# A change to a kernel

A Trainium2 kernel in Tile for eight cores. Each change is traced through the code before it is run; then its result is given, and at the end why.

## The inputs

From the reference program:

~~~python
D_MODEL = 2048
BATCH = 1
SEQ = 256
DEPTH = 1
HEAD_DIM = 128
N_HEADS = D_MODEL // HEAD_DIM
N_HEADS_SB = N_HEADS // 2
N_HEADS_DIL = N_HEADS - N_HEADS_SB
D_SB = N_HEADS_SB * HEAD_DIM
D_DIL = N_HEADS_DIL * HEAD_DIM
QKV_WIDTH = 3 * (D_SB + D_DIL)
DILATED_BRANCHES = ((128, 1), (512, 4), (2048, 16))
QUERY_BLOCK = 128
D_FF = 5504
CONV_WIDTH = 3
ROPE_THETA = 10000.0
RMS_EPS = 1e-6
kernel_name = 'hybrid_stickbreaking_dilated_convffn_layer'
_drawn_inputs = setup_float32
def setup_float32(seed: int = 0) -> dict:
    key = jax.random.key(0)
    ks = jax.random.split(key, 16)
    f32 = jnp.float32
    def gain(k, n):
        return 1.0 + 0.05 * jax.random.normal(k, (DEPTH, n), f32)
    return {
        'x': jax.random.normal(ks[0], (BATCH, SEQ, D_MODEL), f32),
        'pre_mix_gain': gain(ks[1], D_MODEL),
        'post_mix_gain': gain(ks[2], D_MODEL),
        'pre_ffn_gain': gain(ks[3], D_MODEL),
        'post_ffn_gain': gain(ks[4], D_MODEL),
        'w_in': jax.random.normal(ks[5], (DEPTH, D_MODEL, QKV_WIDTH), f32) * D_MODEL ** -0.5,
        'sb_out_gain': gain(ks[6], D_SB),
        'dil_out_gain': gain(ks[7], D_DIL),
        'w_out': jax.random.normal(ks[8], (DEPTH, D_SB + D_DIL, D_MODEL), f32) * (D_SB + D_DIL) ** -0.5,
        'w_up': jax.random.normal(ks[9], (DEPTH, D_MODEL, 2 * D_FF), f32) * D_MODEL ** -0.5,
        'conv_w': jax.random.normal(ks[10], (DEPTH, CONV_WIDTH, 2 * D_FF), f32) * CONV_WIDTH ** -0.5,
        'conv_b': 0.02 * jax.random.normal(ks[11], (DEPTH, 2 * D_FF), f32),
        'w_down': jax.random.normal(ks[12], (DEPTH, D_FF, D_MODEL), f32) * D_FF ** -0.5,
    }
def setup_float32(seed=0):
    import zlib
    import numpy as np
    out = dict(_drawn_inputs(seed))
    spreads = {}
    factors = {'conv_b': 3.435}
    for name, (base, spread) in spreads.items():
        noise = np.random.default_rng([zlib.crc32(name.encode()), seed]).standard_normal(out[name].shape)
        drawn = base * np.exp(spread * noise) if base else spread * noise
        out[name] = __import__('jax').numpy.asarray(drawn.astype(out[name].dtype))
    for name, factor in factors.items():
        out[name] = (out[name] * factor).astype(out[name].dtype)
    return out
def setup_inputs():
    return {k: jnp.asarray(v).astype(jnp.bfloat16) for k, v in setup_float32(0).items()}
~~~

## The kernel

This version passes the check below.

~~~python
import math
import numpy as np
import concourse.bass as bass
from concourse import mybir
BF = mybir.dt.bfloat16
F32 = mybir.dt.float32
I32 = mybir.dt.int32
ACT = mybir.ActivationFunctionType
ALU = mybir.AluOpType
AX = mybir.AxisListType
D = 2048
FF = 5504
FL = FF // 8
EPS = 1e-6
NEG = -1e30
CORES = ("core_a", "core_b", "hbm")
def input_shard_spec():
    return {
        "w_out": (None, None, CORES),
        "w_down": (None, None, CORES),
    }
def _bf16(a):
    import ml_dtypes
    return np.asarray(a, dtype=np.float32).astype(ml_dtypes.bfloat16)
def _constants():
    i = np.arange(128)
    kk, qq = i[:, None], i[None, :]
    def dil_count(d):
        ok = d >= 0
        return (ok & (d <= 128)).astype(int) + (ok & (d % 4 == 0)) + (ok & (d % 16 == 0))
    hi = np.zeros((2, 128, 2, 128), np.float32)
    lo = np.zeros((2, 128, 2, 128), np.float32)
    for b, d in enumerate([qq + 128 - kk, qq - kk]):
        hi[0, :, b] = np.where(d > 0, 0.0, NEG)
        c = dil_count(d)
        lg = np.where(c > 0, np.log(np.maximum(c, 1)), NEG).astype(np.float32)
        h = _bf16(lg).astype(np.float32)
        hi[1, :, b] = h
        lo[1, :, b] = np.where(c > 0, lg - h, 0.0)
    tri = np.where(kk >= qq, -1.0, 0.0)
    ones = np.ones((128, 1), np.float32)
    inv = 10000.0 ** (-np.arange(0, 128, 2, dtype=np.float32) / np.float32(128))
    ang = np.arange(256, dtype=np.float32)[None, :] * inv.astype(np.float32)[:, None]
    cos = np.concatenate([np.cos(ang), np.cos(ang)], 0)
    sin = np.concatenate([np.sin(ang), np.sin(ang)], 0)
    rot = np.zeros((128, 128), np.float32)
    for d in range(64):
        rot[d + 64, d] = -1.0
        rot[d, d + 64] = 1.0
    s = 128.0 ** -0.25
    per = []
    for t in range(2):
        sb, dl = float(t == 0), float(t == 1)
        per.append(np.concatenate([
            (cos if t else np.ones_like(cos)) * s, (sin if t else np.zeros_like(sin)) * s, rot, ones * sb, ones * dl,
            hi[t].reshape(128, 256), lo[t].reshape(128, 256), tri * sb,
        ], 1))
    per = np.stack([per[r // 4] for r in range(8)])
    return _bf16(per), _bf16(np.eye(128))
def kernel(tc, ins, outs):
    nc = tc.nc
    out = outs[0]
    per_np, eye_np = _constants()
    per_d = nc.inline_tensor(per_np, name="per_core_tables")
    eye_d = nc.inline_tensor(eye_np, name="eye_table")
    WP = per_np.shape[2]
    sp, dve, act, pe, pool = nc.sync, nc.vector, nc.scalar, nc.tensor, nc.gpsimd
    from contextlib import ExitStack
    with ExitStack() as st:
        sb = st.enter_context(tc.sbuf_pool(name="sb", bufs=1))
        ps = st.enter_context(tc.psum_pool(name="ps", bufs=1))
        def T(shape, dt, name, tag=None):
            return sb.tile(shape, dt, name=name, **({"tag": tag} if tag else {}))
        def PS(shape, dt, name, bank):
            return ps.tile(shape, dt, name=name, tag=f"bank{bank}")
        HV = range(2)
        og = [T([128, 2, 8, 128], BF, f"og{h}") for h in HV]
        mg = [T([128, 8, 256], BF, f"mg{h}") for h in HV]
        sg1 = [T([8, 128], F32, f"sga{h}") for h in HV]
        sg2 = [T([8, 256], F32, f"sgb{h}") for h in HV]
        yg = [[T([128, 8, 256], BF, f"yg{h}{p}") for p in range(3)] for h in HV]
        fg = [T([128, 8, 256], BF, f"fg{h}") for h in HV]
        tg = [T([128, 8, 2], F32, f"tg{h}") for h in HV]
        xg = [b[:].rearrange("p i r t -> p (i r t)").rearrange("p (r c) -> p r c", r=8) for b in og]
        shared_bufs = og + mg + sg1 + sg2 + yg[0] + yg[1] + fg + tg
        cc = st.enter_context(tc.collective(
            replica_groups=[list(range(8))], shared_outs=[b[:] for b in shared_bufs], sems=len(shared_bufs) + 6))
        sems = iter(cc.sems)
        def gather(dst, mine, rows=False):
            dst = dst[:]
            s = next(sems)
            inc = cc.remote_dma_broadcast_einops(dst, mine, remote_sem=s,
                                                 repeat="R p f -> S (R p) f" if rows else "R p f -> S p R f")
            trigger = cc.last_trigger
            cc.wait_inc(s, inc, acquire=[dst])
            return trigger
        eye = T([128, 128], BF, "eye")
        rowsA = T([40, 128], BF, "rowsA")
        act.dma_start(out=eye[:], in_=eye_d[:, :])
        act.dma_start(out=rowsA[0:16, :], in_=ins["pre_mix_gain"].rearrange("o (k p) -> (o k) p", p=128))
        act.dma_start(out=rowsA[16:32, :], in_=ins["pre_ffn_gain"].rearrange("o (k p) -> (o k) p", p=128))
        act.preload_act_table_set("natural_log_exp_and_others")
        x = ins["x"][0]
        xs = T([128, 2, 2048], BF, "xs", tag="xs")
        for c in range(4):
            sp.dma_start(out=xs[:, :, c * 512:(c + 1) * 512], in_=x.rearrange("(h p) c -> p h c", p=128)[:, :, c * 512:(c + 1) * 512])
        pid = sp.partition_id()
        c256 = pid * 256
        w_in = ins["w_in"][0].rearrange("(k p) c -> p k c", p=128)
        woff = (pid % 4) * 256 + (pid // 4) * 3072
        hoff = (pid % 4) * 256
        win = [T([128, 4, 3, 256], BF, f"win{k}", tag=f"w{k}") for k in range(4)]
        def load_win(kc, g):
            return sp.dma_start(out=win[kc][:, :, g, :], in_=w_in[:, kc * 4:kc * 4 + 4, bass.ds(woff + g * 1024, 256)])
        tab = T([128, WP], BF, "tab")
        per_r = per_d[bass.ds(pid, 1), :, :].rearrange("o p w -> (o p) w")
        for kc in range(4):
            for g in range(2):
                load_win(kc, g)
        sp.dma_start(out=tab[:, 0:642], in_=per_r[:, 0:642])
        load_win(0, 2)
        sp.dma_start(out=tab[:, 642:], in_=per_r[:, 642:])
        bulk = [load_win(kc, 2) for kc in range(1, 4)]
        for row, name, off in ((32, "post_mix_gain", c256), (34, "pre_ffn_gain", c256), (36, "sb_out_gain", hoff), (38, "dil_out_gain", hoff)):
            sp.dma_start(out=rowsA[row:row + 2, :], in_=ins[name][:, bass.ds(off, 256)].rearrange("o (k p) -> (o k) p", p=128))
        xo = T([128, 2, 256], BF, "xo")
        bulk.append(sp.dma_start(out=xo[:], in_=x.rearrange("(h p) c -> p h c", p=128)[:, :, bass.ds(c256, 256)]))
        def sync_after(i, j, why):
            tc.add_manual_dep(i.ins, j.ins.name, mybir.DependencyInfo(mybir.DependencyClass.Sync, mybir.DependencyReason.DATA), reason=why)
        def paced(depth=5, **kw):
            i = sp.dma_start(**kw)
            if len(bulk) >= depth:
                sync_after(i, bulk[-depth], "pace bulk loads")
            bulk.append(i)
            return i
        wo = T([128, 16, 256], BF, "wo", tag="xs")
        w_o = ins["w_out"][0].rearrange("(k p) c -> p k c", p=128)
        for i in range(4):
            paced(out=wo[:, i * 4:i * 4 + 4], in_=w_o[:, i * 4:i * 4 + 4])
        g3b = T([128, 256], BF, "g3b")
        sp.dma_start(out=g3b[:], in_=ins["post_ffn_gain"][:, bass.ds(c256, 256)].to_broadcast([128, 256]))
        rowsB = T([8, FL], BF, "rowsB")
        cw, cb = ins["conv_w"][0], ins["conv_b"]
        fo = pid * FL
        for g in range(2):
            o = fo + g * FF
            sp.dma_start(out=rowsB[g * 4:g * 4 + 3, :], in_=cw[:, bass.ds(o, FL)])
            sp.dma_start(out=rowsB[g * 4 + 3:g * 4 + 4, :], in_=cb[:, bass.ds(o, FL)])
        w_up = ins["w_up"][0].rearrange("(k p) c -> p k c", p=128)
        wuA = [T([128, 8, 752], BF, f"wuA{i}") for i in range(2)]
        wuB = [T([128, 8, 624], BF, f"wuB{i}") for i in range(2)]
        w_up_loads = []
        for grp in (((wuA, 0, 0, 0, 320), (wuB, 0, 1, 0, 256)), ((wuB, 256, 0, 320, 688),), ((wuA, 320, 1, 256, 688),)):
            for i in range(2):
                for dst, o, g, a, b in grp:
                    for k0 in range(0, 8, 2):
                        w_up_loads.append(paced(out=dst[i][:, k0:k0 + 2, o:o + b - a], in_=w_up[:, i * 8 + k0:i * 8 + k0 + 2, bass.ds(fo + g * FF + a, b - a)]))
        wdt = [T([128, 12, 256], BF, f"wd{i}", tag=f"w{i}") for i in range(4)]
        w_dn = ins["w_down"][0].rearrange("(r f) c -> f r c", r=8)
        tiles = [(0, 128), (128, 256), (320, 448), (448, 576), (576, 688), (256, 320)]
        for j in range(6):
            a, b = tiles[j]
            for r in range(0, 8, 4):
                i, e = divmod(j * 8 + r, 12)
                paced(depth=2, out=wdt[i][0:b - a, e:e + 4, :], in_=w_dn[a:b, r:r + 4])
        def wup(k, g, j):
            a, b = tiles[j]
            if j == 5:
                return wuA[k // 8][:, k % 8, 256:384]
            if g == 0:
                return wuA[k // 8][:, k % 8, a:b] if b <= 320 else wuB[k // 8][:, k % 8, a - 64:b - 64]
            return wuB[k // 8][:, k % 8, a:b] if b <= 256 else wuA[k // 8][:, k % 8, a + 64:b + 64]
        cosT, sinT, rotm, flags = tab[:, 0:256], tab[:, 256:512], tab[:, 512:640], tab[:, 640:642]
        m_hi, m_lo, tri = tab[:, 642:898], tab[:, 898:1154], tab[:, 1154:1282]
        E = mybir.EngineType
        st.enter_context(tc.manual_schedule(engines={E.PE, E.DVE, E.Activation, E.Pool}))
        warm = T([128, 512], BF, "warm")
        dve.memset(warm[:], 0.0)
        eyef = T([128, 128], F32, "eyef")
        ones256 = T([128, 256], BF, "ones256")
        pool.memset(ones256[:], 1.0)
        epsc = T([128, 1], F32, "epsc")
        pool.memset(epsc[:], EPS)
        onesm = T([128, 128], BF, "onesm")
        pool.memset(onesm[:], 1.0 / 128.0)
        ones8 = T([8, 128], F32, "ones8")
        pool.memset(ones8[:], 1.0)
        usA = [T([128, 2, 130], F32, f"usA{j}") for j in range(6)]
        for j in range(6):
            pool.memset(usA[j][:, :, 0:2], 0.0)
        ys = [[T([128, 2, 128], BF, f"ys{h}{p}") for p in range(3)] for h in HV]
        for h in HV:
            pool.memset(ys[h][2][:], 0.0)
        pool.tensor_copy(eyef[:], eye[:])
        def keep_warm(n, bank):
            w = PS([128, 512], F32, "wps", bank)
            for _ in range(n):
                pe.matmul(w[:], lhsT=warm[:, 0:128], rhs=warm[:], start=True, stop=True)
        keep_warm(7, 3)
        gA = T([128, 40], F32, "gA")
        hT = T([128, 16, 256], BF, "hT", tag="hT")
        x2T = T([128, 16, 256], BF, "x2T", tag="x2T")
        sxp = T([128, 2, 4], F32, "sxp")
        junk = T([128, 512], BF, "junk")
        qk = [PS([128, 4, 128], F32, f"qk{h}", h) for h in HV]
        ptx = []
        def x2_chunk(q):
            for kk in range(4):
                k = q * 4 + kk
                if q < 2:
                    act.activation(x2T[:, k, :], ptx[q][:, kk, :], ACT.Copy, scale=gA[:, 16 + k:17 + k])
                else:
                    dve.tensor_scalar(out=x2T[:, k, :], in0=ptx[q][:, kk, :], scalar1=gA[:, 16 + k:17 + k], scalar2=None, op0=ALU.mult)
        for q in range(4):
            ptx.append(PS([128, 4, 256], BF, f"ptx{q}", 4 + q))
            for h in HV:
                for kk in range(4):
                    k = q * 4 + kk
                    pe.transpose(ptx[q][:, kk, h * 128:(h + 1) * 128], xs[:, h, k * 128:(k + 1) * 128], eye[:])
            if q == 0:
                pt = PS([128, 32], BF, "ptA", 2)
                pe.transpose(pt[:], rowsA[0:32, :], eye[0:32, 0:32])
                dve.tensor_copy(gA[:, 0:32], pt[:])
            for h in HV:
                act.activation(junk[:], xs[:, h, q * 512:(q + 1) * 512], ACT.Square, accum_out=sxp[:, h, q:q + 1])
            for kk in range(4):
                k = q * 4 + kk
                dve.tensor_scalar(out=hT[:, k, :], in0=ptx[q][:, kk, :], scalar1=gA[:, k:k + 1], scalar2=None, op0=ALU.mult)
        x2_chunk(0)
        def qk_mm(h, ks):
            for k in ks:
                for n in range(4):
                    i, g = divmod(n, 2)
                    pe.matmul(qk[h][:, n, :], lhsT=win[k // 4][:, k % 4, g, i * 128:(i + 1) * 128], rhs=hT[:, k, h * 128:(h + 1) * 128],
                              start=(k == 0 and n == 0), stop=(k == 15 and n == 3))
        def v_mm(h, ks):
            for k in ks:
                pe.matmul(vp[h][:], lhsT=hT[:, k, h * 128:(h + 1) * 128], rhs=win[k // 4][:, k % 4, 2, :],
                          start=(k == 0), stop=(k == 15))
        sx = T([128, 2], F32, "sx")
        x2_chunk(2)
        dve.reduce_sum(out=sx[:], in_=sxp[:], axis=AX.X)
        def rsqrt_mean(dst, src, tmp):
            act.activation(tmp, src, ACT.Ln, scale=1.0 / D, bias=epsc[:])
            return act.activation(dst, tmp, ACT.Exp, scale=-0.5)
        sxb = T([128, 256], F32, "sxb")
        r0b = T([128, 256], BF, "r0b")
        cosr = T([128, 256], BF, "cosr")
        sinr = T([128, 256], BF, "sinr")
        f32t = T([128, 256], F32, "f32t")
        keep_warm(3, 3)
        qk_mm(0, range(0, 4))
        qk_mm(1, range(0, 2))
        qk_mm(0, range(4, 8))
        qk_mm(1, range(2, 4))
        qk_mm(0, range(8, 12))
        x2_chunk(1)
        spx = PS([128, 256], F32, "spx", 3)
        for h in HV:
            pe.matmul(spx[:, h * 128:(h + 1) * 128], lhsT=sx[:, h:h + 1].to_broadcast([128, 128]), rhs=eyef[:], start=True, stop=True)
        rsqrt_mean(r0b[:], spx[:], f32t[:])
        r0 = T([128, 2], F32, "r0")
        r0t = T([128, 2], F32, "r0t")
        qk_mm(0, range(12, 16))
        def each(name, shape, dt, tag=None):
            return [T(shape, dt, f"{name}{h}", tag=tag and f"{tag}{h}") for h in HV]
        q0, t1, t2 = each("q0_", [128, 4, 128], BF, "gl"), each("t1_", [128, 4, 128], BF, "ta"), each("t2_", [128, 4, 128], BF, "tb")
        qr = [T([128, 4, 128], BF, f"qr{h}") for h in HV]
        za, spl, P = ([T([128, 2, 1 + h, 128], dt, f"{n}{h}", tag=f"{n}{h}") for h in HV] for n, dt in (("za", F32), ("spl", BF), ("P", BF)))
        mx, dg, sq = each("mx", [128, 2], F32), each("dgm", [128, 2, 128], BF), each("sq", [128, 2, 2, 128], BF)
        d2, oT, vs = each("d2_", [128, 2, 128], F32), each("oT", [128, 2, 128], BF), each("vs", [128, 256], BF)
        TS = [slice(h * 128, (h + 1) * 128) for h in HV]
        isf = T([128, 2], F32, "isf")
        nall, ndil, dones, sones = (T([128, 128], BF, n) for n in ("nall", "ndil", "dones", "sones"))
        def bc(ap, n, at=1):
            shape = list(ap.shape)
            shape.insert(at, n)
            return ap.unsqueeze(at).to_broadcast(shape)
        def rope_a(h):
            act.activation(q0[h][:], qk[h][:], ACT.Copy)
            dve.tensor_tensor(out=t1[h][:], in0=q0[h][:], in1=bc(cosr[:, TS[h]], 4), op=ALU.mult)
        def rope_b(h, bank):
            rp = PS([128, 4, 128], F32, f"rp{h}", bank)
            pe.matmul(rp[:], lhsT=rotm, rhs=q0[h][:], start=True, stop=True)
            dve.tensor_tensor(out=t2[h][:], in0=rp[:], in1=bc(sinr[:, TS[h]], 4), op=ALU.mult)
            dve.tensor_tensor(out=qr[h][:], in0=t1[h][:], in1=t2[h][:], op=ALU.add)
        def scores(name, h, last, bank):
            t = PS([128, 2, 1 + h, 128], F32, f"{name}{h}", bank)
            a = 0 if h else 128
            for n, m in enumerate((m_hi, m_lo)):
                pe.matmul(t[:].rearrange("p i b q -> p i (b q)"), lhsT=eye[:], rhs=bc(m[:, a:256], 2), start=(n == 0), stop=False)
            for i in HV:
                for b in range(1 + h):
                    pe.matmul(t[:, i, b, :], lhsT=qr[b][:, 2 * i + 1, :], rhs=qr[h][:, 2 * i, :], start=False, stop=(last and i == 1 and b == h))
            return t
        def sp_a(h, z):
            dve.tensor_scalar(out=za[h][:].bitcast(I32), in0=z[:].bitcast(I32), scalar1=0x7fffffff, scalar2=None, op0=ALU.bitwise_and)
            act.activation(za[h][:], za[h][:], ACT.Exp, scale=-1.0)
            act.activation(za[h][:], za[h][:], ACT.Ln, bias=1.0)
        def sp_b(h, z):
            dve.scalar_tensor_tensor(out=spl[h][:], in0=z[:], scalar=0.0, in1=za[h][:], op0=ALU.max, op1=ALU.add)
        def row_max(h, bank):
            t = PS([128, 2, 128 * (1 + h)], F32, f"zq{h}", bank)
            for b in range(1 + h):
                m = m_hi[:, 0:128] if b < h else m_hi[:, 128:256]
                pe.matmul(t[:, :, b * 128:(b + 1) * 128], lhsT=m, rhs=bc(eye[:], 2), start=(b == 0), stop=False)
            for i in HV:
                for b in range(1 + h):
                    pe.matmul(t[:, i, b * 128:(b + 1) * 128], lhsT=qr[h][:, 2 * i, :], rhs=qr[b][:, 2 * i + 1, :], start=False, stop=(i == 1 and b == h))
            return t
        def max_dg(h, t):
            dve.reduce_max(out=mx[h][:], in_=t[:], axis=AX.X)
            for i in HV:
                dve.tensor_scalar(out=dg[h][:, i, :], in0=eye[:], scalar1=mx[h][:, i:i + 1], scalar2=None, op0=ALU.mult)
        def probs(h, z2):
            pe.matmul(z2[:], lhsT=ndil[:], rhs=bc(dg[h][:], 1 + h, 2), start=False, stop=False)
            if h:
                pe.matmul(z2[:, :, 0, :], lhsT=nall[:], rhs=spl[h][:, :, 1, :], start=False, stop=False)
            pe.matmul(z2[:], lhsT=tri, rhs=spl[h][:], start=False, stop=True)
            act.activation(P[h][:], z2[:], ACT.Exp)
        def heads_a(h, bank):
            n = PS([128, 2, 2, 128], F32, f"nd{h}", bank)
            for i in HV:
                for b in range(1 + h):
                    pe.matmul(n[:, 0, i, :], lhsT=vs[b][:, i * 128:(i + 1) * 128], rhs=P[h][:, i, b, :], start=(b == 0), stop=(b == h))
            pe.matmul(n[:, 1], lhsT=sones[:], rhs=ones256[:], start=True, stop=False)
            for b in range(1 + h):
                pe.matmul(n[:, 1], lhsT=dones[:], rhs=P[h][:, :, b, :], start=False, stop=(b == h))
            act.activation(sq[h][:, 0], n[:, 0], ACT.Square)
            act.activation(sq[h][:, 1], n[:, 1], ACT.Square, scale=math.sqrt(EPS))
            return n
        def heads_b(h, n, bank):
            ss = PS([128, 2, 128], F32, f"ss{h}", bank)
            for a in range(2):
                pe.matmul(ss[:], lhsT=onesm[:], rhs=sq[h][:, a], start=(a == 0), stop=(a == 1))
            act.activation(d2[h][:], ss[:], ACT.Ln)
            act.activation(d2[h][:], d2[h][:], ACT.Exp, scale=-0.5)
        def heads_c(h, n):
            for i in HV:
                dve.scalar_tensor_tensor(out=oT[h][:, i, :], in0=n[:, 0, i, :], scalar=hg[:, i:i + 1], in1=d2[h][:, i, :], op0=ALU.mult, op1=ALU.mult)
                gather(og[h][:, i], oT[h][:, i])
        x2_chunk(3)
        dve.tensor_tensor(out=cosr[:], in0=r0b[:], in1=cosT, op=ALU.mult)
        dve.tensor_tensor(out=sinr[:], in0=r0b[:], in1=sinT, op=ALU.mult)
        pool.tensor_copy(isf[:], flags)
        for t, src, col, m in ((nall, ones256, 0, -1.0), (ndil, ones256, 1, -1.0), (dones, ones256, 1, 1.0), (sones, onesm, 0, 1.0)):
            pool.tensor_scalar(out=t[:], in0=src[:, 0:128], scalar1=isf[:, col:col + 1], scalar2=m, op0=ALU.mult, op1=ALU.mult)
        rope_a(0)
        act.activation(sxb[:], spx[:], ACT.Copy)
        rsqrt_mean(r0[:], sx[:], r0t[:])
        qk_mm(1, range(4, 6))
        rope_b(0, 4)
        vp = [PS([128, 256], F32, "vp0", 2)]
        v_mm(0, range(0, 8))
        zA = scores("z", 0, True, 5)
        sp_a(0, zA)
        zqA = row_max(0, 6)
        max_dg(0, zqA)
        sp_b(0, zA)
        yA = scores("y", 0, False, 7)
        v_mm(0, range(8, 16))
        act.activation(vs[0][:], vp[0][:], ACT.Copy, scale=r0[:, 0:1])
        probs(0, yA)
        hg = T([128, 2], F32, "hg")
        gg = T([128, 2], F32, "gg")
        ptb = PS([128, 8], BF, "ptb", 3)
        pe.transpose(ptb[:], rowsA[32:40, :], eye[32:40, 32:40])
        dve.tensor_copy(gA[:, 32:40], ptb[:])
        dve.tensor_scalar(out=hg[:], in0=gA[:, 36:38], scalar1=isf[:, 0:1], scalar2=None, op0=ALU.mult)
        dve.scalar_tensor_tensor(out=hg[:], in0=gA[:, 38:40], scalar=isf[:, 1:2], in1=hg[:], op0=ALU.mult, op1=ALU.add)
        dve.tensor_tensor(out=gg[:], in0=gA[:, 32:34], in1=gA[:, 34:36], op=ALU.mult)
        qk_mm(1, range(6, 7))
        nA = heads_a(0, 0)
        qk_mm(1, range(7, 9))
        heads_b(0, nA, 4)
        heads_c(0, nA)
        qk_mm(1, range(9, 16))
        rope_a(1)
        vp.append(PS([128, 256], F32, "vp1", 3))
        v_mm(1, range(0, 8))
        rope_b(1, 5)
        xoT = T([128, 2, 256], BF, "xoT")
        def own_x(bank):
            pxo = PS([128, 2, 256], BF, "pxo", bank)
            for c in range(2):
                for h in HV:
                    pe.transpose(pxo[:, c, TS[h]], xo[:, h, c * 128:(c + 1) * 128], eye[:])
            act.activation(xoT[:], pxo[:], ACT.Copy)
        ms, sqm, mraw, m1 = (each(n, [128, 2, 128], BF) for n in ("ms", "sqm", "mraw", "m1"))
        prod = each("prod", [128, 2, 2, 128], BF)
        st1, st2r = each("st1", [1, 128], F32), each("st2r", [1, 256], F32)
        def out_proj(h, banks):
            mp = [PS([128, 128], F32, f"mp{h}{c}", banks[c]) for c in range(2)]
            for i in range(2):
                for c in range(2):
                    for r in range(8):
                        pe.matmul(mp[c][:], lhsT=wo[:, 2 * r + i, c * 128:(c + 1) * 128], rhs=og[h][:, i, r, :],
                                  start=(i == 0 and r == 0), stop=(i == 1 and r == 7))
            for c in range(2):
                act.activation(sqm[h][:, c], mp[c][:], ACT.Square)
                dve.tensor_scalar(out=ms[h][:, c], in0=mp[c][:], scalar1=gg[:, c:c + 1], scalar2=None, op0=ALU.mult)
            return mp
        def mix_send(h, mp, bank):
            s1 = PS([1, 128], F32, f"s1_{h}", bank)
            for c in range(2):
                pe.matmul(s1[:], lhsT=ones256[:, 0:1], rhs=sqm[h][:, c], start=(c == 0), stop=(c == 1))
            act.activation(st1[h][:], s1[:], ACT.Copy)
            gather(sg1[h], st1[h][:], rows=True)
            for c in range(2):
                act.activation(mraw[h][:, c], mp[c][:], ACT.Copy)
            return gather(mg[h], ms[h][:].rearrange("p c t -> p (c t)"))
        def cross_a0(h):
            for c in range(2):
                dve.tensor_scalar(out=m1[h][:, c], in0=mraw[h][:, c], scalar1=gA[:, 32 + c:33 + c], scalar2=None, op0=ALU.mult)
        def cross_a(h):
            dve.tensor_tensor(out=prod[h][:, :, 0], in0=m1[h][:], in1=xoT[:, :, TS[h]], op=ALU.mult)
            dve.tensor_tensor(out=prod[h][:, :, 1], in0=m1[h][:], in1=m1[h][:], op=ALU.mult)
        def cross_b(h, bank):
            s2 = PS([1, 256], F32, f"s2_{h}", bank)
            for c in range(2):
                pe.matmul(s2[:], lhsT=ones256[:, 0:1], rhs=prod[h][:, c], start=(c == 0), stop=(c == 1))
            dve.tensor_copy(st2r[h][:], s2[:])
            gather(sg2[h], st2r[h][:], rows=True)
        r1w = each("r1w", [128, 128], BF)
        r1f, tq, r2s = (each(n, [128, 128], F32) for n in ("r1f", "tq", "r2s"))
        r1t, r2t = (each(n, [128, 128], F32, "rt") for n in ("r1t", "r2t"))
        x1T = T([128, 2, 16, 128], BF, "x1T", tag="hT")
        def mix_norm(h, bank):
            p = PS([128, 128], F32, f"sm{h}", bank)
            pe.matmul(p[:], lhsT=ones8[:], rhs=sg1[h][:], start=True, stop=True)
            rsqrt_mean(r1w[h][:], p[:], r1t[h][:])
            act.activation(r1f[h][:], r1t[h][:], ACT.Exp, scale=-0.5)
        def x1_chunk(h, q):
            a, b = ((0, 2), (2, 6), (6, 10), (10, 16))[q]
            dst = x1T[:, h, a:b, :]
            dve.tensor_tensor(out=dst, in0=mg[h][:, a // 2:b // 2].rearrange("p r (c t) -> p (r c) t", c=2), in1=bc(r1w[h][:], b - a), op=ALU.mult)
            dve.tensor_tensor(out=dst, in0=dst, in1=x2T[:, a:b, TS[h]], op=ALU.add)
        def x1_norm(h, bank):
            p = PS([128, 2, 128], F32, f"sn{h}", bank)
            pe.matmul(p[:], lhsT=ones8[:], rhs=sg2[h][:], start=True, stop=True)
            t = tq[h][:]
            dve.tensor_tensor(out=t, in0=r1f[h][:], in1=p[:, 1], op=ALU.mult)
            dve.scalar_tensor_tensor(out=t, in0=p[:, 0], scalar=2.0, in1=t, op0=ALU.mult, op1=ALU.add)
            dve.tensor_tensor(out=t, in0=t, in1=r1f[h][:], op=ALU.mult)
            dve.tensor_tensor(out=t, in0=t, in1=sxb[:, TS[h]], op=ALU.add)
            return rsqrt_mean(r2s[h][:], t, r2t[h][:])
        x1o = [T([128, 256], BF, f"x1o{h}") for h in HV]
        def residual_a(h):
            pool.tensor_tensor(out=m1[h][:], in0=m1[h][:], in1=bc(r1w[h][:], 2), op=ALU.mult)
        def residual_b(h, bank):
            mn = PS([128, 256], F32, f"mn{h}", bank)
            pe.matmul(mn[:], lhsT=eye[:], rhs=xo[:, h, :], start=True, stop=False)
            for c in range(2):
                pe.matmul(mn[:, TS[c]], lhsT=m1[h][:, c], rhs=eye[:], start=False, stop=(c == 1))
            act.activation(x1o[h][:], mn[:], ACT.Copy)
            gather(xg[h], x1o[h][:])
        gB = T([128, 48], F32, "gB")
        def conv_params(bank):
            ptc = PS([128, 7, 8], BF, "ptc", bank)
            for j, (a, b) in enumerate(tiles[:5] + [(256, 384), (192, 320)]):
                pe.transpose(ptc[0:b - a, j, :], rowsB[:, a:b], eye[0:8, 0:8])
            return ptc
        def conv_params_copy(ptc):
            dve.tensor_copy(gB[:, 0:32], ptc[:, 0:4, :].rearrange("p j s -> p (j s)"))
            dve.tensor_copy(gB[0:112, 32:40], ptc[0:112, 4, :])
            dve.tensor_copy(gB[0:64, 40:44], ptc[0:64, 5, 0:4])
            dve.tensor_copy(gB[64:128, 40:44], ptc[64:128, 6, 4:8])
        class Tile:
            def __init__(self, j, h, bank, acc):
                self.j, self.h, self.bank, self.tag = j, h, bank, acc
                self.n = tiles[j][1] - tiles[j][0] if j < 5 else 128
                self.G = 1 if j == 5 else 2
                self.u = None
            def mm(self, ks=range(16), gs=(0, 1)):
                if self.u is None:
                    self.u = PS([128, 2, 128], F32, f"u{self.j}{self.h}", self.bank)
                    self.first = True
                for k in ks:
                    for g in gs[:self.G]:
                        pe.matmul(self.u[0:self.n, g, :], lhsT=wup(k, g, self.j), rhs=x1T[:, self.h, k, :],
                                  start=self.first, stop=(k == 15 and g == self.G - 1))
                        self.first = False
            def conv_a(self):
                n, G, j, h = self.n, self.G, self.j, self.h
                self.us = us = usA[j] if h == 0 else T([128, 2, 130], F32, f"usB{j}", tag=("za1", "spl1")[j % 2])
                if h:
                    pool.tensor_copy(us[0:n, 0:G, 0:2], usA[j][0:n, 0:G, 128:130])
                dve.tensor_tensor(out=us[0:n, 0:G, 2:130], in0=self.u[0:n, 0:G, :], in1=bc(r2s[h][0:n, :], G), op=ALU.mult)
                self.acc = T([128, 2, 128], F32, f"acc{j}{h}", tag=self.tag)
                for g in range(G):
                    col = j * 8 + g * 4
                    act.activation(self.acc[0:n, g], us[0:n, g, 2:130], ACT.Identity, scale=gB[0:n, col + 2:col + 3], bias=gB[0:n, col + 3:col + 4])
            def tap(self, g, tap):
                n, col = self.n, self.j * 8 + g * 4 + tap
                dve.scalar_tensor_tensor(out=self.acc[0:n, g], in0=self.us[0:n, g, tap:tap + 128], scalar=gB[0:n, col:col + 1], in1=self.acc[0:n, g], op0=ALU.mult, op1=ALU.add)
            def conv_b(self, split=False):
                n = self.n
                split = split and self.G == 2
                if split:
                    t = T([128, 128], F32, f"tap{self.j}{self.h}", tag=("za0", "P1")[self.j % 2])
                    col = self.j * 8 + 4
                    act.activation(t[0:n], self.us[0:n, 1, 0:128], ACT.Copy, scale=gB[0:n, col:col + 1])
                for g in range(self.G):
                    self.tap(g, 1)
                    if g == 0 or not split:
                        self.tap(g, 0)
                if split:
                    pool.tensor_tensor(out=self.acc[0:n, 1], in0=self.acc[0:n, 1], in1=t[0:n], op=ALU.add)
            def gelu(self):
                self.gl = T([128, 128], F32, f"gel{self.j}{self.h}", tag=f"gl{self.j % 2}")
                if self.j < 5:
                    return act.activation(self.gl[0:self.n], self.acc[0:self.n, 0], ACT.Gelu_apprx_tanh)
                return act.activation(self.gl[64:128], self.acc[0:64, 0], ACT.Gelu_apprx_tanh)
            def send(self):
                j, n, y = self.j, self.n, ys[self.h][self.j // 2]
                if j < 5:
                    pool.tensor_tensor(out=y[0:n, j % 2], in0=self.gl[0:n], in1=self.acc[0:n, 1], op=ALU.mult)
                else:
                    pool.tensor_tensor(out=y[0:64, 1], in0=self.gl[64:128], in1=self.acc[64:128, 0], op=ALU.mult)
                if j % 2:
                    gather(yg[self.h][j // 2], y[:].rearrange("p a t -> p (a t)"))
        def down(h, f, cols, j):
            n = tiles[j][1] - tiles[j][0]
            for r in range(8):
                pe.matmul(f, lhsT=yg[h][j // 2][0:n, r, TS[j % 2]], rhs=wdt[(j * 8 + r) // 12][0:n, (j * 8 + r) % 12, cols],
                          start=(j == 0 and r == 0), stop=(j == 5 and r == 7))
        mp = out_proj(0, (0, 2))
        mgA = mix_send(0, mp, 6)
        sync_after(w_up_loads[15], mgA, "keep the queue short for the mix exchange")
        v_mm(1, range(8, 16))
        zB = scores("z", 1, True, 7)
        act.activation(vs[1][:], vp[1][:], ACT.Copy, scale=r0[:, 1:2])
        sp_a(1, zB)
        cross_a0(0)
        zqB = row_max(1, 4)
        own_x(5)
        cross_a(0)
        max_dg(1, zqB)
        sp_b(1, zB)
        yB = scores("y", 1, False, 6)
        mix_norm(0, 3)
        ptc = conv_params(4)
        conv_params_copy(ptc)
        probs(1, yB)
        cross_b(0, 5)
        x1_chunk(0, 0)
        x1_chunk(0, 1)
        TAGS = ("ta0", "tb0", "ta1", "tb1")
        A = [Tile(j, 0, (0, 2, 4, 5, 6, 0)[j], TAGS[(0, 1, 2, 3, 0, 1)[j]]) for j in range(6)]
        B = [Tile(j, 1, (1, 3, 2, 4, 5, 6)[j], TAGS[(2, 3, 0, 1, 2, 3)[j]]) for j in range(6)]
        for q, ks in enumerate((range(0, 2), range(2, 6), range(6, 10), range(10, 16))):
            A[0].mm(ks)
            A[1].mm(ks)
            if q == 0:
                nB = heads_a(1, 1)
                x1_chunk(0, 2)
                x1_chunk(0, 3)
            if q == 1:
                heads_b(1, nB, 3)
                heads_c(1, nB)
            if q == 2:
                x1_norm(0, 4)
        A[0].conv_a()
        A[1].conv_a()
        A[2].mm(gs=(0,))
        A[3].mm(gs=(0,))
        A[0].conv_b()
        A[1].conv_b()
        mp = out_proj(1, (1, 3))
        A[4].mm(range(8), gs=(0,))
        mix_send(1, mp, 7)
        cross_a0(1)
        cross_a(1)
        A[4].mm(range(8, 16), gs=(0,))
        cross_b(1, 7)
        A[2].mm(gs=(1,))
        mix_norm(1, 7)
        A[2].conv_a()
        A[3].mm(range(8), gs=(1,))
        x1_chunk(1, 0)
        x1_chunk(1, 1)
        A[3].mm(range(8, 16), gs=(1,))
        last = x1_norm(1, 7)
        with tc.issue_after(last.ins):
            act.preload_act_table_set("gelu_apprx_tanh_and_others")
        x1_chunk(1, 2)
        x1_chunk(1, 3)
        for t in A[0:2]:
            t.gelu()
            t.send()
        A[3].conv_a()
        A[2].conv_b()
        seq = A[2:] + B
        for n, t in enumerate(seq):
            if n + 1 < len(seq) and n:
                nx = seq[n + 1]
                nx.mm(gs=(1,) if nx is A[4] else (0, 1))
                nx.conv_a()
            if t is not A[2]:
                t.conv_b(True)
            last = t.gelu()
            if n:
                seq[n - 1].send()
            if n in (2, 3):
                residual_a(n - 2)
            if n in (5, 6):
                residual_b(n - 5, 7)
        with tc.issue_after(last.ins):
            act.preload_act_table_set("natural_log_exp_and_others")
        seq[-1].send()
        st2 = [T([128, 2], F32, f"st2{h}") for h in HV]
        for h in HV:
            dve.memset(st2[h][:], 0.0)
        fs = [T([128, 256], BF, f"fs{h}") for h in HV]
        s2 = T([128, 2], F32, "s2")
        r3 = T([128, 2], F32, "r3")
        r3t = T([128, 2], F32, "r3t")
        fin = T([128, 2, 2048], BF, "fin", tag="hT")
        sc = T([128, 2, 512], BF, "sc", tag="x2T")
        pieces = [[slice(0, 256)], TS]
        for h in HV:
            for a, cols in enumerate(pieces[h]):
                w = cols.stop - cols.start
                f = PS([128, w], F32, f"fp{h}{a}", 1 + h + a)
                for j in range(6):
                    down(h, f[:], cols, j)
                act.activation(junk[:, 0:w], f[:], ACT.Square, accum_out=st2[h][:, a:a + 1])
                if a == len(pieces[h]) - 1:
                    gather(tg[h], st2[h][:])
                dve.tensor_tensor(out=fs[h][:, cols], in0=f[:], in1=g3b[:, cols], op=ALU.mult)
                gather(fg[h][:, :, cols], fs[h][:, cols])
            dve.reduce_sum(out=s2[:, h:h + 1], in_=tg[h][:].rearrange("p r s -> p (r s)"), axis=AX.X)
            rsqrt_mean(r3[:, h:h + 1], s2[:, h:h + 1], r3t[:, h:h + 1])
            def cut(c):
                return [t.rearrange("p r c -> p (r c)")[:, c * 512:(c + 1) * 512] for t in (
                    fin[:, h].rearrange("p (r c) -> p r c", c=256), xg[h], fg[h][:])]
            def store(c):
                sp.dma_start(out=out[0, h * 128:(h + 1) * 128, c * 512:(c + 1) * 512], in_=fin[:, h, c * 512:(c + 1) * 512])
            for n, c in enumerate((1, 3)):
                o, x1, f = cut(c)
                act.activation(sc[:, n], f, ACT.Copy, scale=r3[:, h:h + 1])
                o0, x10, f0 = cut(c - 1)
                dve.scalar_tensor_tensor(out=o0, in0=f0, scalar=r3[:, h:h + 1], in1=x10, op0=ALU.mult, op1=ALU.add)
                store(c - 1)
                dve.tensor_tensor(out=o, in0=sc[:, n], in1=x1, op=ALU.add)
                store(c)
~~~

## The check

Each version is built for the chip and then run in the instruction-level simulator with its race detector on. The run must end, and the outputs must be finite and agree with the reference within bounds. A version can fail by a data race, a semaphore race, a deadlock, NaN or inf, wrong values, a read of memory that it has not written, or a refusal by the build. The simulator fills memory that was never written with NaN and refuses most reads of bytes that still belong to an earlier tile. Tile gives a tile its slot at its first write; tiles of one tag take their slots in the order in which the code first writes them, while other ready work may be reordered; a deadlock over slots is found when the kernel is built.

## Change 1, to the kernel above

~~~diff
--- before.py
+++ after.py
@@ -227,10 +227,12 @@
                 k = q * 4 + kk
                 dve.tensor_scalar(out=hT[:, k, :], in0=ptx[q][:, kk, :], scalar1=gA[:, k:k + 1], scalar2=None, op0=ALU.mult)
         x2_chunk(0)
-        def qk_mm(h, ks):
+        def qk_mm(h, ks, gs=(0, 1)):
             for k in ks:
                 for n in range(4):
                     i, g = divmod(n, 2)
+                    if g not in gs:
+                        continue
                     pe.matmul(qk[h][:, n, :], lhsT=win[k // 4][:, k % 4, g, i * 128:(i + 1) * 128], rhs=hT[:, k, h * 128:(h + 1) * 128],
                               start=(k == 0 and n == 0), stop=(k == 15 and n == 3))
         def v_mm(h, ks):
@@ -238,7 +240,6 @@
                 pe.matmul(vp[h][:], lhsT=hT[:, k, h * 128:(h + 1) * 128], rhs=win[k // 4][:, k % 4, 2, :],
                           start=(k == 0), stop=(k == 15))
         sx = T([128, 2], F32, "sx")
-        x2_chunk(2)
         dve.reduce_sum(out=sx[:], in_=sxp[:], axis=AX.X)
         def rsqrt_mean(dst, src, tmp):
             act.activation(tmp, src, ACT.Ln, scale=1.0 / D, bias=epsc[:])
@@ -252,16 +253,17 @@
         qk_mm(0, range(0, 4))
         qk_mm(1, range(0, 2))
         qk_mm(0, range(4, 8))
-        qk_mm(1, range(2, 4))
-        qk_mm(0, range(8, 12))
-        x2_chunk(1)
         spx = PS([128, 256], F32, "spx", 3)
         for h in HV:
             pe.matmul(spx[:, h * 128:(h + 1) * 128], lhsT=sx[:, h:h + 1].to_broadcast([128, 128]), rhs=eyef[:], start=True, stop=True)
         rsqrt_mean(r0b[:], spx[:], f32t[:])
         r0 = T([128, 2], F32, "r0")
         r0t = T([128, 2], F32, "r0t")
-        qk_mm(0, range(12, 16))
+        qk_mm(0, range(8, 12))
+        x2_chunk(1)
+        x2_chunk(2)
+        for g in range(2):
+            qk_mm(0, range(12, 16), (g,))
         def each(name, shape, dt, tag=None):
             return [T(shape, dt, f"{name}{h}", tag=tag and f"{tag}{h}") for h in HV]
         q0, t1, t2 = each("q0_", [128, 4, 128], BF, "gl"), each("t1_", [128, 4, 128], BF, "ta"), each("t2_", [128, 4, 128], BF, "tb")
@@ -294,7 +296,7 @@
                     pe.matmul(t[:, i, b, :], lhsT=qr[b][:, 2 * i + 1, :], rhs=qr[h][:, 2 * i, :], start=False, stop=(last and i == 1 and b == h))
             return t
         def sp_a(h, z):
-            dve.tensor_scalar(out=za[h][:].bitcast(I32), in0=z[:].bitcast(I32), scalar1=0x7fffffff, scalar2=None, op0=ALU.bitwise_and)
+            act.activation(za[h][:], z[:], ACT.Abs)
             act.activation(za[h][:], za[h][:], ACT.Exp, scale=-1.0)
             act.activation(za[h][:], za[h][:], ACT.Ln, bias=1.0)
         def sp_b(h, z):
@@ -318,26 +320,27 @@
                 pe.matmul(z2[:, :, 0, :], lhsT=nall[:], rhs=spl[h][:, :, 1, :], start=False, stop=False)
             pe.matmul(z2[:], lhsT=tri, rhs=spl[h][:], start=False, stop=True)
             act.activation(P[h][:], z2[:], ACT.Exp)
-        def heads_a(h, bank):
-            n = PS([128, 2, 2, 128], F32, f"nd{h}", bank)
+        def heads_a(h, bank, bank2):
+            den = PS([128, 2, 128], F32, f"den{h}", bank2)
+            pe.matmul(den[:], lhsT=sones[:], rhs=ones256[:], start=True, stop=False)
+            for b in range(1 + h):
+                pe.matmul(den[:], lhsT=dones[:], rhs=P[h][:, :, b, :], start=False, stop=(b == h))
+            act.activation(sq[h][:, 1], den[:], ACT.Square, scale=math.sqrt(EPS))
+            n = PS([128, 2, 128], F32, f"nd{h}", bank)
             for i in HV:
                 for b in range(1 + h):
-                    pe.matmul(n[:, 0, i, :], lhsT=vs[b][:, i * 128:(i + 1) * 128], rhs=P[h][:, i, b, :], start=(b == 0), stop=(b == h))
-            pe.matmul(n[:, 1], lhsT=sones[:], rhs=ones256[:], start=True, stop=False)
-            for b in range(1 + h):
-                pe.matmul(n[:, 1], lhsT=dones[:], rhs=P[h][:, :, b, :], start=False, stop=(b == h))
-            act.activation(sq[h][:, 0], n[:, 0], ACT.Square)
-            act.activation(sq[h][:, 1], n[:, 1], ACT.Square, scale=math.sqrt(EPS))
+                    pe.matmul(n[:, i, :], lhsT=vs[b][:, i * 128:(i + 1) * 128], rhs=P[h][:, i, b, :], start=(b == 0), stop=(b == h))
+            act.activation(sq[h][:, 0], n[:], ACT.Square)
             return n
         def heads_b(h, n, bank):
             ss = PS([128, 2, 128], F32, f"ss{h}", bank)
-            for a in range(2):
-                pe.matmul(ss[:], lhsT=onesm[:], rhs=sq[h][:, a], start=(a == 0), stop=(a == 1))
+            for a in (1, 0):
+                pe.matmul(ss[:], lhsT=onesm[:], rhs=sq[h][:, a], start=(a == 1), stop=(a == 0))
             act.activation(d2[h][:], ss[:], ACT.Ln)
             act.activation(d2[h][:], d2[h][:], ACT.Exp, scale=-0.5)
         def heads_c(h, n):
             for i in HV:
-                dve.scalar_tensor_tensor(out=oT[h][:, i, :], in0=n[:, 0, i, :], scalar=hg[:, i:i + 1], in1=d2[h][:, i, :], op0=ALU.mult, op1=ALU.mult)
+                dve.scalar_tensor_tensor(out=oT[h][:, i, :], in0=n[:, i, :], scalar=hg[:, i:i + 1], in1=d2[h][:, i, :], op0=ALU.mult, op1=ALU.mult)
                 gather(og[h][:, i], oT[h][:, i])
         x2_chunk(3)
         dve.tensor_tensor(out=cosr[:], in0=r0b[:], in1=cosT, op=ALU.mult)
@@ -348,7 +351,7 @@
         rope_a(0)
         act.activation(sxb[:], spx[:], ACT.Copy)
         rsqrt_mean(r0[:], sx[:], r0t[:])
-        qk_mm(1, range(4, 6))
+        qk_mm(1, range(2, 4))
         rope_b(0, 4)
         vp = [PS([128, 256], F32, "vp0", 2)]
         v_mm(0, range(0, 8))
@@ -369,12 +372,12 @@
         dve.tensor_scalar(out=hg[:], in0=gA[:, 36:38], scalar1=isf[:, 0:1], scalar2=None, op0=ALU.mult)
         dve.scalar_tensor_tensor(out=hg[:], in0=gA[:, 38:40], scalar=isf[:, 1:2], in1=hg[:], op0=ALU.mult, op1=ALU.add)
         dve.tensor_tensor(out=gg[:], in0=gA[:, 32:34], in1=gA[:, 34:36], op=ALU.mult)
-        qk_mm(1, range(6, 7))
-        nA = heads_a(0, 0)
-        qk_mm(1, range(7, 9))
+        qk_mm(1, range(4, 5))
+        nA = heads_a(0, 0, 6)
+        qk_mm(1, range(5, 7))
         heads_b(0, nA, 4)
         heads_c(0, nA)
-        qk_mm(1, range(9, 16))
+        qk_mm(1, range(7, 16))
         rope_a(1)
         vp.append(PS([128, 256], F32, "vp1", 3))
         v_mm(1, range(0, 8))
@@ -444,16 +447,18 @@
             dve.tensor_tensor(out=t, in0=t, in1=r1f[h][:], op=ALU.mult)
             dve.tensor_tensor(out=t, in0=t, in1=sxb[:, TS[h]], op=ALU.add)
             return rsqrt_mean(r2s[h][:], t, r2t[h][:])
-        x1o = [T([128, 256], BF, f"x1o{h}") for h in HV]
+        x1o = T([128, 2, 256], BF, "x1o")
         def residual_a(h):
             pool.tensor_tensor(out=m1[h][:], in0=m1[h][:], in1=bc(r1w[h][:], 2), op=ALU.mult)
-        def residual_b(h, bank):
-            mn = PS([128, 256], F32, f"mn{h}", bank)
-            pe.matmul(mn[:], lhsT=eye[:], rhs=xo[:, h, :], start=True, stop=False)
-            for c in range(2):
-                pe.matmul(mn[:, TS[c]], lhsT=m1[h][:, c], rhs=eye[:], start=False, stop=(c == 1))
-            act.activation(x1o[h][:], mn[:], ACT.Copy)
-            gather(xg[h], x1o[h][:])
+        def residual_b(bank):
+            mn = PS([128, 2, 256], F32, "mn", bank)
+            pe.matmul(mn[:], lhsT=eye[:], rhs=xo[:], start=True, stop=False)
+            for h in HV:
+                for c in range(2):
+                    pe.matmul(mn[:, h, TS[c]], lhsT=m1[h][:, c], rhs=eye[:], start=False, stop=(h == 1 and c == 1))
+            act.activation(x1o[:], mn[:], ACT.Copy)
+            for h in HV:
+                gather(xg[h], x1o[:, h])
         gB = T([128, 48], F32, "gB")
         def conv_params(bank):
             ptc = PS([128, 7, 8], BF, "ptc", bank)
@@ -526,25 +531,21 @@
                           start=(j == 0 and r == 0), stop=(j == 5 and r == 7))
         mp = out_proj(0, (0, 2))
         mgA = mix_send(0, mp, 6)
-        sync_after(w_up_loads[15], mgA, "keep the queue short for the mix exchange")
+        sync_after(w_up_loads[11], mgA, "keep the queue short for the mix exchange")
         v_mm(1, range(8, 16))
         zB = scores("z", 1, True, 7)
         act.activation(vs[1][:], vp[1][:], ACT.Copy, scale=r0[:, 1:2])
+        cross_a0(0)
+        mix_norm(0, 3)
         sp_a(1, zB)
-        cross_a0(0)
         zqB = row_max(1, 4)
         own_x(5)
-        cross_a(0)
+        yB = scores("y", 1, False, 6)
+        x1_chunk(0, 0)
         max_dg(1, zqB)
+        keep_warm(2, 0)
+        x1_chunk(0, 1)
         sp_b(1, zB)
-        yB = scores("y", 1, False, 6)
-        mix_norm(0, 3)
-        ptc = conv_params(4)
-        conv_params_copy(ptc)
-        probs(1, yB)
-        cross_b(0, 5)
-        x1_chunk(0, 0)
-        x1_chunk(0, 1)
         TAGS = ("ta0", "tb0", "ta1", "tb1")
         A = [Tile(j, 0, (0, 2, 4, 5, 6, 0)[j], TAGS[(0, 1, 2, 3, 0, 1)[j]]) for j in range(6)]
         B = [Tile(j, 1, (1, 3, 2, 4, 5, 6)[j], TAGS[(2, 3, 0, 1, 2, 3)[j]]) for j in range(6)]
@@ -552,17 +553,23 @@
             A[0].mm(ks)
             A[1].mm(ks)
             if q == 0:
-                nB = heads_a(1, 1)
                 x1_chunk(0, 2)
+            if q == 1:
+                probs(1, yB)
                 x1_chunk(0, 3)
-            if q == 1:
-                heads_b(1, nB, 3)
-                heads_c(1, nB)
+                cross_a(0)
+                cross_b(0, 5)
             if q == 2:
-                x1_norm(0, 4)
+                nB = heads_a(1, 1, 7)
+        heads_b(1, nB, 3)
+        heads_c(1, nB)
+        A[2].mm(range(0, 8), gs=(0,))
+        x1_norm(0, 7)
+        A[2].mm(range(8, 16), gs=(0,))
+        ptc = conv_params(5)
+        conv_params_copy(ptc)
         A[0].conv_a()
         A[1].conv_a()
-        A[2].mm(gs=(0,))
         A[3].mm(gs=(0,))
         A[0].conv_b()
         A[1].conv_b()
@@ -588,6 +595,8 @@
         for t in A[0:2]:
             t.gelu()
             t.send()
+        for h in HV:
+            residual_a(h)
         A[3].conv_a()
         A[2].conv_b()
         seq = A[2:] + B
@@ -601,10 +610,8 @@
             last = t.gelu()
             if n:
                 seq[n - 1].send()
-            if n in (2, 3):
-                residual_a(n - 2)
-            if n in (5, 6):
-                residual_b(n - 5, 7)
+            if n == 4:
+                residual_b(7)
         with tc.issue_after(last.ins):
             act.preload_act_table_set("natural_log_exp_and_others")
         seq[-1].send()
~~~

### Trace

1. The hunks in order.
 - `qk_mm` gains `gs`, which filters the four column groups of `qk[h]` (banks 0 and 1).
 - `x2_chunk(2)` (DVE, reads bank 6) moves later. `spx` (bank 3) and `rsqrt_mean(r0b...)` move earlier. k 12..15 of half 0 runs in two passes.
 - `sp_a` uses `ACT.Abs` on ScalarE in place of an integer AND on VectorE.
 - `heads_a` splits its tile into `den` (`bank2`) and `n` (`bank`). `heads_b` reverses its accumulation order. `heads_c` indexes `n[:, i, :]`.
 - `qk_mm(1, ...)` ranges shift. `heads_a(0, 0, 6)` appears.
 - `x1o` becomes one tile, and `residual_b` builds both halves in bank 7.
 - `sync_after` moves from load 15 to load 11.
 - The middle section is reordered. `x1_norm(0)` goes to bank 7, `conv_params` to bank 5, `heads_a(1, 1, 7)`, and `keep_warm(2, 0)` is added.
 - `residual_a` moves before the `seq` loop. `residual_b(7)` runs at n == 4.

2. Do the split passes keep the `qk[0]` group whole? n = 2i + g, so pass g=0 issues n = 0, 2 and pass g=1 issues n = 1, 3 for k = 12..15. `start` fires only at k=0, n=0, in the first call. `stop` needs k=15, n=3, which is the last matmul of the second pass. Every (k, n) pair occurs once, and `rope_a(0)` follows. For half 1 the ranges are 0-2, 2-4, 4-5, 5-7 and 7-16, all before `rope_a(1)`. Coverage is complete.

3. Early banks, one slot per tag, with the compute engines in written order.
 - Bank 3: warm-up, then `spx`, whose last read is the `sxb` copy; then `ptb`, `vp1`.
 - Bank 5: `ptx[1]`, last read by `x2_chunk(1)`, then `zA`.
 - Bank 6: `ptx[2]`, whose moved read `x2_chunk(2)` is still written before `row_max(0, 6)`.
 - Bank 7: `ptx[3]`, read by `x2_chunk(3)` before `yA`.
 No old reader is written after a new first write. ScalarE waits on `spx` before `x2_chunk(1)`, but the matmuls feeding `spx` need only `sx` and `eyef`, both earlier, so no circle forms.

4. `act.activation(za[h][:], z[:], ACT.Abs)` reads fp32 PSUM and writes fp32 SBUF, both legal for ScalarE. The Trainium skill's page "ScalarE: Activation LUTs" lists abs among the cheap fillers present in every table set, so the preloaded set serves it. A masked score near -1e30 gives 1e30, then Exp of the negative gives 0, then Ln(1) gives 0. These match the old AND mask, with no inf.

5. `heads_a`: `den` is [128, 2, 128] fp32, 1 KiB. Its first matmul has `start=True` over all 256 columns, and the `dones` matmuls add to that. In `n`, each i opens with `start=(b == 0)`. Could i=1's start spoil i=0? The Trainium skill's PSUM page says a first matmul clears bits and not data over the bank, and i=0 has already finished all its b terms. In half 0 there is only b=0, with start and stop together. `heads_b` iterates (1, 0), starts at a=1 and stops at a=0; both `sq` halves are written before it. `heads_c` takes [128, 128] slices of `n`, matching `d2[h][:, i, :]`.

6. Banks for these: den0 takes bank 6 after `zqA`, read by `max_dg(0)`. nd0 takes bank 0 after `rope_a(0)`. Then s1_0 takes bank 6 after den0's Square. For half 1, den1 takes bank 7 after `zB`, whose last reader `sp_b(1, zB)` precedes the q loop; nd1 takes bank 1 after `qk[1]`.

7. Middle section, bank by bank.
 - Bank 0: mp00 (read by `sqm`, `ms`, `mraw` in `mix_send`), two warm matmuls, A[0]. The warm tile has no reader.
 - Bank 3: vp1, read into `vs[1]` before `mix_norm(0, 3)`; then ss1, then mp11.
 - Bank 4: zqB, read by `max_dg(1)`, then A[2]; `x1_norm` and `ptc` no longer use it.
 - Bank 5: rp1, pxo, s2_0 (copied to `st2r`), ptc (copied to `gB`), A[3]. `conv_params_copy(ptc)` is written before `A[3].mm`.
 - Bank 6: yB until the Exp in `probs(1, yB)` at q == 1, then A[4], well later.
 - Bank 7: zB, den1, sn0, s1_1, s2_1, sm1, sn1, mn.
 No bank has a late reader.

8. Reads moved ahead of writers? Chunks of `x1T`: k 0-1 and 2-5 are written before the loop, 6-9 at q == 0 before q=2, and 10-15 at q == 1 before q=3. `x1_chunk(0, 0)` needs `r1w[0]` from `mix_norm(0, 3)`, now above it. `x1T` shares tag `hT`; the last `hT` reader, `v_mm(1, range(8, 16))`, is above. `probs` at q == 1 has `dg[1]` and `spl[1]`, and `heads_a(1)` at q == 2 has `P[1]`. `cross_a(0)` has `m1[0]` and `xoT`. `conv_a` needs `r2s[0]` and `gB`, both written just above it.

9. A[2] is now issued k 0..7 then 8..15 for g=0; `self.first` gives one start, and g=1 later meets cleared bits in its own columns and overwrites, then adds. `stop` falls at k=15, g=1.

10. `sync_after(w_up_loads[11], mgA, ...)`: group one has 2 × 2 × 4 = 16 loads, so 11 is the last k0 of `wuA[1]`. Could the mix exchange need load 11 or anything paced behind it? `mgA` needs `wo`, `gg` and `og[0]`, whose loads precede all w_up loads. w_up is first read by A[0].mm, after `mgA`. Nothing behind load 11 (later w_up, `wdt`) feeds the exchange. No cycle.

11. `residual_b`: `mn` is [128, 2, 256] fp32, 2048 bytes, exactly one bank; N = 512 is within one matmul's limit. The identity matmul starts over all of it, then four 128-column products add, with stop at h=1, c=1. `residual_a` needs `m1[h]`, already read by `cross_a(h)`, and `r1w[1]` from `mix_norm(1, 7)`, written earlier. `x1o[:, h]` is [128, 256], as `gather` expects.

12. The sharp question: `xg[h]` overlays `og[h]`, and the broadcast now leaves at n == 4 for both halves. Can a peer still be reading `og[1]` in `out_proj(1)`? The sent data depends on `r1w[1]`, computed from `sg1[1]` rows of all eight cores. Each core sends its row only after `s1`, which sums `sqm` of both c, and both come from completed `mp` groups holding all `og[1]` reads. `r1w[0]` gives the same for `og[0]`. The data chain orders it, whatever the position in the loop.

13. Gathers: og 4, sg1 2, mg 2, sg2 2, yg 6, xg 2, tg 2, fg 3 make 23 against 18 + 6 = 24 semaphores, one each. Every core issues the same order, and each wait's send is written earlier. The internals of the collective helper are not printed.

14. No fault survives. The riskiest new access is the earlier `gather(xg[h], x1o[:, h])` over `og`; `pool.tensor_tensor(out=m1[h][:], in0=m1[h][:], in1=bc(r1w[h][:], 2), op=ALU.mult)` closes it, through `sg1`. The forecast is a pass, with the residual doubt on the tighter reordering and the unseen helper.

Verdict before the run: it passes the check (chance of passing: 88 in 100).

### Result

The version passed the check.

## Why change 1 passed

A near version deadlocked:

~~~text
concourse.bass_interp.DeadlockException: Deadlock detected!
Tile sn0_876 (needed by I-877, InstMatmult from kernel.py::443) is waiting for a slot of tag 'bank4' of pool 'ps' (bufs=1); all of that tag's slots are held by u20_867.
If the tiles on a line above must be live at the same time, raise bufs= for their tag or give some of them another tag.
Core 0, ins I-878, InstTensorTensor from kernel.py::445 deadlocked waiting for instruction I-877, InstMatmult from kernel.py::443 to complete in instruction I-878
Core 0, ins I-879, InstTensorScalarPtr from kernel.py::446 deadlocked waiting for instruction I-877, InstMatmult from kernel.py::443 to complete in instruction I-879
[cut]
~~~

From that version to this one:

~~~diff
--- before.py
+++ after.py
@@ -565,5 +565,5 @@
         heads_c(1, nB)
         A[2].mm(range(0, 8), gs=(0,))
-        x1_norm(0, 4)
+        x1_norm(0, 7)
         A[2].mm(range(8, 16), gs=(0,))
         ptc = conv_params(5)
~~~

The likeliest break is the norm written inside the open accumulation of A[2]. `A[2].mm(range(0, 8), gs=(0,))` first writes `u20`, whose bank comes from `(0, 2, 4, 5, 6, 0)[j]`: bank 4. That tile stays live past `A[2].mm(range(8, 16), gs=(0,))` and `A[2].mm(gs=(1,))`, up to its reader in `A[2].conv_a()`.

With `x1_norm(0, 7)`, `sn0` takes bank 7. The previous holder there is den1, whose one reader, the Square in `heads_a(1, 1, 7)`, is written earlier, so the slot comes free.

The near version asked for bank 4 at that spot. Its message says `sn0_876`, needed by I-877, waits for a slot of 'bank4' held by `u20_867`. Under `tc.manual_schedule` TensorE keeps written order, so the remaining A[2] matmuls stand behind I-877, and the release of `u20` needs them and `conv_a`. I-878 and I-879, the first two vector operations of `x1_norm`, wait in turn.

The kernel before change 1 used `x1_norm(0, 4)` safely because it stood at `q == 2`, before A[2] opened bank 4.

The deciding rule comes from the message and the code: a `bufs=1` tag is reused only after the earlier tile's last access, and that access must not stand behind the waiting write.

On a chip. No chip run of this version is shown, and a pass in the simulator leaves that open.

The trace in hindsight. The forecast was right. Step 7 decided it: "Bank 4: zqB, read by max_dg(1), then A[2]; x1_norm and ptc no longer use it", with den1 before sn0 on bank 7. It did not spell out that A[2] is still open at that point, and step 14 ranked the `xg` overlay as riskier. The counts hold on recount: 23 gathers against 24 semaphores, load 11 as the last `k0` of `wuA[1]`, and 2048 bytes for `mn`. The run settles the doubt over the reordering in the simulator. Step 13 rested on the collective helper, which is not printed.

To carry over. When a helper that allocates a PSUM tile is moved between two parts of one accumulation, check that its bank is not the one the open tile holds under `bufs=1`, and that the last reader of its own bank's previous holder is already written.
